# A change to a kernel

A Trainium2 kernel in raw Bass. Each change is traced through the code before it is run; then its result is given, and at the end why.

## The inputs

From the reference program:

~~~python
D_MODEL = 1024
BATCH = 1
SEQ = 256
DEPTH = 1
MEM_LEN = 256
DA_HEADS = 4
DA_QK_DIM = 64
DA_V_DIM = 2 * DA_QK_DIM
DA_QK_WIDTH = DA_HEADS * 2 * DA_QK_DIM
DA_WIDTH = DA_HEADS * DA_V_DIM
Q_BLOCK = 128
HG_HEADS = 4
HG_K = 128
HG_V = 128
HG_WIDTH = HG_HEADS * HG_K
HG_CHUNK = 64
CA_HEADS = 4
CA_DIM = 128
CA_WIDTH = CA_HEADS * CA_DIM
N_BRANCH = 3
IN_WIDTHS = (DA_QK_WIDTH, DA_QK_WIDTH, DA_WIDTH,
             HG_WIDTH, HG_WIDTH, HG_HEADS * HG_V, HG_HEADS * HG_V,
             CA_WIDTH, N_BRANCH * D_MODEL)
IN_TOTAL = sum(IN_WIDTHS)
N_EXPERTS = 16
N_GROUPS = 4
EXPERTS_PER_GROUP = N_EXPERTS // N_GROUPS
TOP_K = 2
D_EXPERT = 512
EPS = 1e-6
kernel_name = "hybrid_diffattn_hgrn2_memxattn_groupmoe"
_drawn_inputs = setup_inputs
def setup_inputs(seed: int = 0) -> dict:
    key = jax.random.key(seed)
    ks = jax.random.split(key, 20)
    f32 = jnp.float32
    D = D_MODEL
    n = lambda k, shape, s: jax.random.normal(k, shape, f32) * s
    return {
        "x": n(ks[0], (BATCH, SEQ, D), 1.0),
        "mem": n(ks[1], (BATCH, MEM_LEN, D), 1.0),
        "g_mix": 1.0 + n(ks[2], (DEPTH, D), 0.02),
        "w_in": n(ks[3], (DEPTH, D, IN_TOTAL), D ** -0.5),
        "da_lambda": n(ks[4], (DEPTH, 4, DA_QK_DIM), 0.1),
        "da_sub_g": 1.0 + n(ks[5], (DEPTH, DA_V_DIM), 0.02),
        "hg_lower_bounds": n(ks[6], (DEPTH, HG_WIDTH), 0.1),
        "hg_out_g": 1.0 + n(ks[7], (DEPTH, HG_V), 0.02),
        "g_mem": 1.0 + n(ks[8], (DEPTH, D), 0.02),
        "w_mem_kv": n(ks[9], (DEPTH, D, 2 * CA_WIDTH), D ** -0.5),
        "w_branch": n(ks[10], (DEPTH, N_BRANCH, DA_WIDTH, D), DA_WIDTH ** -0.5),
        "w_out": n(ks[11], (DEPTH, D, D), 0.5 * D ** -0.5),
        "g_ffn": 1.0 + n(ks[12], (DEPTH, D), 0.02),
        "w_router": n(ks[13], (D, N_EXPERTS), D ** -0.5),
        "router_bias": n(ks[14], (N_EXPERTS,), 0.01),
        "w_exp_gate": n(ks[15], (DEPTH, N_EXPERTS, D, D_EXPERT), D ** -0.5),
        "w_exp_up": n(ks[16], (DEPTH, N_EXPERTS, D, D_EXPERT), D ** -0.5),
        "w_exp_down": n(ks[17], (DEPTH, N_EXPERTS, D_EXPERT, D), 0.5 * D_EXPERT ** -0.5),
        "g_final": 1.0 + n(ks[18], (D,), 0.02),
    }
def setup_inputs(seed=0):
    import zlib
    import numpy as np
    out = dict(_drawn_inputs(seed))
    spreads = {}
    factors = {'da_lambda': 58.724,
     'hg_out_g': 20.341,
     'g_mem': 8.0,
     'g_final': 8.447,
     'da_sub_g': 5.471,
     'g_ffn': 3.359}
    for name, (base, spread) in spreads.items():
        noise = np.random.default_rng([zlib.crc32(name.encode()), seed]).standard_normal(out[name].shape)
        drawn = base * np.exp(spread * noise) if base else spread * noise
        out[name] = __import__('jax').numpy.asarray(drawn.astype(out[name].dtype))
    for name, factor in factors.items():
        out[name] = (out[name] * factor).astype(out[name].dtype)
    return out
~~~

## The kernel

This version passes the check below. Parts that the changes do not touch are left out, as marked.

~~~python
from contextlib import ExitStack
import concourse.bass as bass
from concourse import mybir
ALU = mybir.AluOpType
ACT = mybir.ActivationFunctionType
AX_X = mybir.AxisListType.X
F32 = mybir.dt.float32
F32R = mybir.dt.float32r
I32 = mybir.dt.int32
P = 128
SEQ = 256
TT = SEQ // P
D = 1024
KT = D // P
HEADS = 4
W = 512
WT = W // P
QK = 64
HALF = W
# ... lines 20 to 22 left out
N_EXPERTS = 16
PAIRS = N_EXPERTS // 2
GROUPS = 4
SLOTS = P // 2
ROUNDS = SEQ // SLOTS
SLOT = 4096
RING = 4
# ... lines 30 to 32 left out
IN_BLOCK = {"hg_f": 4, "hg_q": 3, "hg_i": 5, "hg_g": 6, "da_q": 0, "da_k": 1, "da_v": 2,
            "ca_q": 7, "gate_da0": 8, "gate_da1": 9, "gate_hg0": 10, "gate_hg1": 11,
            "gate_ca0": 12, "gate_ca1": 13}
UNITS = ["hg_f", "hg_q", "hg_i", "hg_g", "da_q", "da_k", "da_v", "mv", "mk", "ca_q",
         "gate_hg0", "gate_hg1", "gate_da0", "gate_da1", "gate_ca0", "w_hg", "gate_ca1",
         "w_da", "w_ca", "w_out0", "w_out1"]
NU = len(UNITS)
TURNED = {"hg_f", "hg_q", "da_q", "da_k", "mk", "ca_q"}
BRANCH = {"w_da": 0, "w_hg": 1, "w_ca": 2}
JOBS = []
# ... lines 43 to 50 left out
def side_work(job):
    work = []
# ... lines 53 to 56 left out
    if job in (11, 12):
# ... lines 58 to 66 left out
    if 13 <= job < 13 + HEADS:
        work.append(("ca_o", job - 13))
    if 12 <= job < 12 + HEADS:
        work.append(("ca_t", job - 12))
    if 11 <= job < 11 + HEADS:
# ... lines 72 to 77 stand in the diff
    chunks = [(n, q) for n in range(NJ) for q in range(PARTS[n])]
    done = 0
# ... lines 80 to 92 left out
def build(nc, x_in, mem_in, g_mix, w_in, da_lambda, da_sub_g, lower, out_g, g_mem, w_mem_kv,
          w_branch, w_out, g_ffn, w_router, router_bias, w_gate, w_up, w_down, g_final, out):
    with ExitStack() as ctx:
        def sem(name):
            return ctx.enter_context(nc.semaphore(name))
        bank = [ctx.enter_context(nc.psum_tensor(f"bank{i}", [P, 512], F32)) for i in range(8)]
        KIB = 256
        arena = ctx.enter_context(nc.sbuf_tensor("arena", [P, 207 * KIB + KIB // 2], F32))
        base = nc.sbuf_base - (207 * KIB + KIB // 2) * 4
        def at_(name, kib, *shape, dt=F32):
            return nc.alloc_sbuf_tensor_at(name, [P, *shape], dt, offset=base + int(kib * 1024))
# ... lines 104 to 106 left out
        act_hi = at_("act_hi", 72, KT, SEQ, dt=F32R)
        act_lo = at_("act_lo", 80, KT, SEQ, dt=F32R)
# ... lines 109 to 111 left out
        mem = at_("mem", 140, TT, D)
# ... lines 113 to 125 left out
        gain = at_("gain", 192, D)
# ... lines 127 to 129 left out
        ident = at_("ident", 200.5, P)
# ... lines 131 to 134 left out
        small = at_("small", 205.25, 160)
        wr = at_("wr", 205.875, KT, N_EXPERTS)
        bias_r = at_("bias_r", 206.375, N_EXPERTS)
        lower_t = at_("lower_t", 206.4375, HEADS)
        ints = at_("ints", 206.5, SLOTS, dt=I32)
        lam_in = at_("lam_in", 156, 4, QK)
        normed = at_("normed", 120, TT, D)
        mem_n = at_("mem_n", 128, TT, D)
        q_da = at_("q_da", 132, HEADS, SEQ)
        k_da = at_("k_da", 136, HEADS, SEQ)
        mem_hi = at_("mem_hi", 140, KT, SEQ, dt=F32R)
        mem_lo = at_("mem_lo", 120, KT, SEQ, dt=F32R)
        mk_t = at_("mk_t", 144, HEADS, SEQ)
        q_ca = at_("q_ca", 140, HEADS, SEQ)
        merged = at_("merged", 140, TT, D)
        o_hg = at_("o_hg", 148, TT, HEADS, P)
# ... lines 151 to 164 stand in the diff
        ones = p_da_t[:, P:2 * P]
        slot_no = p_da_t[:, 2 * P:2 * P + SLOTS]
        falling = p_da_t[:, 3 * P - N_EXPERTS:3 * P]
        route = p_da[:, :, :].rearrange("p m s -> p (m s)")
        PAD = N_EXPERTS + 2
        note = route[:, 320:580]
        def route_buf(n, cols=N_EXPERTS):
            return route[:, n * TT * PAD:(n + 1) * TT * PAD].rearrange("p (t e) -> p t e", t=TT)[:, :, 0:cols]
        score, hot, sel, msel, eq, hot1, comb, slot_of = (route_buf(i) for i in range(8))
        comb_p, slot_of_p = route_buf(6, PAD), route_buf(7, PAD)
        ss_x, v_x, y_x, n_x = (small[:, i:i + 2] for i in (0, 2, 4, 6))
        lam_c, nlam_c = small[:, 8:9], small[:, 9:10]
        lam_w = small[:, 10:16]
        mx = small[:, 16:24]
        sm = small[:, 24:32]
        ss_h, v_h, y_h, n_h = (small[:, i:i + 8] for i in (32, 40, 48, 56))
# ... lines 181 to 196 stand in the diff
        dve_step = sem("dve_step")
        act_step = sem("act_step")
        squares_done, normed_ready = sem("squares_done"), sem("normed_ready")
        turned_done, turned_read = sem("turned_done"), sem("turned_read")
        rest_read = sem("rest_read")
# ... lines 202 to 204 left out
        dve_read = sem("dve_read")
# ... lines 206 to 220 left out
        logits_done, logits_exp, hot_ready, rank_done, routed = (
            sem(n) for n in ("logits_done", "logits_exp", "hot_ready", "rank_done", "routed"))
# ... lines 223 to 230 left out
        out_ready, stored = sem("out_ready"), sem("stored")
        silu_ready, shifted = sem("silu_ready"), sem("shifted")
        def bcast(src, *dims):
            return src.partition_broadcast(P)
        def jobs_with(n):
            return 1 + max(i for i, (u, _) in enumerate(JOBS) if u == UNITS[n])
        def expert_slot(m):
# ... lines 238 to 244 stand in the diff
        def chunk_used_by(g):
            n = max(j for j in range(NJ) if sum(PARTS[:j]) <= g)
# ... lines 247 to 249 left out
        def chunk_of(n, q):
            u, half = JOBS[n]
            w = slot[UNITS.index(u) % RING][:, :].rearrange("p (k n) -> p k n", n=D if u in BRANCH else W)
            if u in TURNED:
                return w[:, :, q * P:(q + 1) * P], "p (k n) -> p k n", P
            if u in BRANCH:
                return w[:, 2 * q:2 * q + 2, half * HALF:(half + 1) * HALF], "p (k n) -> p k n", W
            return w[:, 2 * q:2 * q + 2, :], "p (k n) -> p k n", W
        def split_rest(eng, n, q):
            g = chunk_no(n, q)
            src, as_, width = chunk_of(n, q)
            eng.wait_ge(hi_ready, g + 1)
            eng.tensor_tensor(w_lo[g % 4][:, :].rearrange(as_, n=width), src,
                              w_hi[g % 4][:, :].bitcast(F32).rearrange(as_, n=width), ALU.subtract)\
               .then_inc(lo_ready[g % 2], 1)
# ... lines 265 to 267 left out
        def _(sp):
            w_in_v = w_in.rearrange("(k p) (b n) -> p b k n", p=P, n=W)
            w_kv_v = w_mem_kv.rearrange("(k p) (b n) -> p b k n", p=P, n=W)
# ... lines 271 to 279 stand in the diff
                if n >= RING:
                    sp.wait_ge(job_done, jobs_with(n - RING))
                if u in IN_BLOCK:
                    src = w_in_v[:, IN_BLOCK[u]]
                elif u in ("mk", "mv"):
                    src = w_kv_v[:, 0 if u == "mk" else 1]
                elif u in BRANCH:
                    src = w_branch[BRANCH[u]].rearrange("(k p) n -> p k n", p=P)
                else:
                    src = w_out_v[:, int(u[-1])]
                dst = slot[n % RING][:, :].rearrange("p (k n) -> p k n", n=src.shape[-1])
                sp.dma_start(dst, src).then_inc(slot_loaded[n % RING], 16)
            def load_quad(quad, first):
                for m in range(6 * QUAD):
                    pair, kind, e = m // 6, m % 6 // 2, m % 2
                    w = (w_gate, w_up, w_down)[kind]
                    s = expert_slot(m)
                    if isinstance(quad, int) and quad == 0 and m < 8:
                        if m == 0:
                            sp.wait_ge(job_done, jobs_with(UNITS.index("w_hg")))
                            sp.wait_ge(day_done, 2)
                            sp.wait_ge(cao_done, HEADS)
                        elif m < 6:
                            sp.wait_ge(job_done, jobs_with(UNITS.index(
                                {1: "w_da", 2: "w_ca", 4: "w_ca", 3: "w_out0", 0: "w_out1"}[s])))
                    else:
                        sp.wait_ge(unit_done, quad * 24 + (m + 1 - 8))
                    src = w[bass.ds((first + pair) * 2 + e, 1)].rearrange("a (k p) n -> p (a k) n", p=P)
# ... lines 308 to 322 left out
        def _(pool):
            steps = [0]
            def then(ins):
                steps[0] += 1
                ins.then_inc(pool_step, 1)
                pool.wait_ge(pool_step, steps[0])
            then(pool.memset(ident[:, :], 0.0))
            pool.affine_select(out=ident[:, :], in_=ident[:, :], compare_op=ALU.not_equal, fill=1.0, base=0,
                               pattern=[[-1, P]], channel_multiplier=1).then_inc(consts_made, 1)
            then(pool.memset(masks[:, :], 1.0))
            for l, m in enumerate(LEVELS[1:8]):
                v = masks[:, l * 64:(l + 1) * 64].rearrange("p (b j) -> p b j", j=m)
                then(pool.affine_select(out=v, in_=v, compare_op=ALU.is_ge, fill=0.0, base=0,
                                        pattern=[[-2 * m, 64 // m], [0, m]], channel_multiplier=1))
                then(pool.affine_select(out=v, in_=v, compare_op=ALU.is_ge, fill=0.0, base=m - 1,
                                        pattern=[[2 * m, 64 // m], [0, m]], channel_multiplier=-1))
# ... lines 339 to 344 left out
            pool.affine_select(out=distance[:, P:3 * P], in_=distance[:, P:3 * P], compare_op=ALU.is_ge,
                               fill=NEG, base=P, pattern=[[-1, SEQ]], channel_multiplier=1)\
                .then_inc(consts_made, 1)
            for q in (0, 2):
                split_rest(pool, 0, q)
            for what, n, q in ORDER:
# ... lines 351 to 364 stand in the diff
            def then(ins):
# ... lines 366 to 372 stand in the diff
                      (lower_t[:, :], lower.rearrange("l (h p) -> p (l h)", p=P)),
                      (wr[:, :, :], w_router.rearrange("(k p) n -> p k n", p=P))]
            for dst, src in smalls:
                act.dma_start(dst, src, allow_slow_non_contiguous=dst.shape[-1] == HEADS)\
                    .then_inc(small_loaded, 16)
            n_square = [0]
            def squares(src, loaded=None):
                for t in range(TT):
                    if loaded:
                        act.wait_ge(loaded[t], 16)
                    n_square[0] += 1
                    act.activation(tmp[:, :], src[:, t, :], ACT.Square, accum_out=ss_x[:, t:t + 1])\
                        .then_inc(squares_done, 1)
                    act.wait_ge(squares_done, n_square[0])
            def split_chunk(n, q):
# ... lines 388 to 413 stand in the diff
            copies = {"hg_i": v_hg, "da_q": q_da, "da_k": k_da, "da_v": v_da, "mk": mk_t, "mv": mv, "ca_q": q_ca}
            def read_job(n):
                u, _ = JOBS[n]
# ... lines 417 to 425 left out
                elif u in ("hg_q", "hg_g"):
                    if u == "hg_q":
                        act.wait_ge(normed_ready, 4)
# ... lines 429 to 434 left out
                else:
                    if u == "gate_ca1":
                        act.wait_ge(dve_read, 2)
# ... lines 438 to 440 left out
            for what, n, k in ORDER:
                if what == "split":
                    split_chunk(n, k)
                elif what == "read":
                    if n in ACT_JOBS:
                        read_job(n)
                    if JOBS[n][0].startswith("w_out"):
                        half = int(JOBS[n][0][-1])
                        act.wait_ge(dve_read, 7 + half)
                        for t in range(TT):
                            n_square[0] += 1
                            act.activation(tmp[:, 0:W], x[:, t, half * W:(half + 1) * W], ACT.Square,
                                           accum_out=ss_half[:, 2 * half + t:2 * half + t + 1])\
                                .then_inc(squares_done, 1)
                            act.wait_ge(squares_done, n_square[0])
                elif what == "turn_merge":
                    act.wait_ge(dao_done, HEADS)
                    act.dma_start(gain[:, :], bcast(g_ffn[0])).then_inc(gffn_loaded, 16)
                    for b in range(4):
                        round_turned(act_hi, 2 * b, 4 + b, 9 + b)
                elif what == "side":
# ... lines 462 to 468 stand in the diff
                                       ACT.Copy).then_inc(hgy_read, 1)
                    if kind == "da_s":
# ... lines 471 to 479 left out
                    if kind == "da_t":
                        act.wait_ge(dat_done, k + 1)
                        act.activation(p_da_t[:, :], bank[7][:, 0:384], ACT.Copy).then_inc(dat_read, 1)
                    if kind == "da_y":
                        act.wait_ge(day_done, k + 1)
                        act.activation(flat(y_hi[0])[:, k * 512:(k + 1) * 512], bank[4 + 2 * k][:, :],
                                       ACT.Copy).then_inc(day_read, 1)
# ... lines 487 to 495 left out
                    if kind == "ca_t":
                        act.wait_ge(cat_done, k + 1)
                        act.activation(flat(p_ca_t), bank[6][:, :], ACT.Copy).then_inc(cat_read, 1)
# ... lines 499 to 516 stand in the diff
                for c in range(2):
                    act.wait_ge(pick_done, g * 2 + (c + 1))
                    act.activation(picked[:, 4 * c:4 * c + 4, :],
                                   bank[6 + c][:, :].rearrange("p (k s) -> p k s", k=4),
                                   ACT.Copy).then_inc(pick_read, 1)
            def pair(r, p):
                i = r * PAIRS + p
                act.wait_ge(ct_done, i + 1)
                act.activation(hot_t[:, :], bank[4][:, 0:SEQ], ACT.Copy).then_inc(ct_read, 1)
                act.wait_ge(unit_done, i * 6 + 2)
                act.activation(sig[:, :], bank[0][:, :], ACT.Sigmoid).then_inc(gate_sig, 1)
                read_pick(r * (PAIRS + 1) + p + 1)
                act.wait_ge(a_done, i + 1)
                act.activation(a_t[:, :, :], bank[0][:, :].rearrange("p (a s) -> p a s", a=WT),
                               ACT.Copy).then_inc(a_read, 1)
# ... lines 532 to 552 left out
        def _(pe):
            pe.wait_ge(consts_made, 1)
            def turn(src, banks, first):
                last = None
                for b in banks:
                    for k in (2 * (b - first), 2 * (b - first) + 1):
                        for t in range(TT):
                            c = (k % 2) * SEQ + t * P
                            last = pe.transpose(bank[b][:, c:c + P], src[:, t, k * P:(k + 1) * P], ident[:, :])
                    last.then_inc(turned_done, 1)
# ... lines 563 to 706 left out
            def turn_merge():
                pe.wait_ge(day_rest, 2)
                pe.wait_ge(cao_rest, HEADS)
                for b in range(4):
                    if b % 2 == 0:
                        pe.wait_ge(merged_ready, 3 + b // 2)
                    for k in (2 * b, 2 * b + 1):
                        for t in range(TT):
                            c = (k % 2) * SEQ + t * P
# ... lines 716 to 721 stand in the diff
                elif what == "turn_merge":
                    turn_merge()
                elif what == "side":
                    kind = n
# ... lines 726 to 731 stand in the diff
                        hg_o(k)
                    elif kind == "hg_y":
# ... lines 734 to 753 left out
                    elif kind == "ca_s":
                        ca_s(k)
                    elif kind == "ca_t":
# ... lines 757 to 777 stand in the diff
                pe.wait_ge(hots_ready, g + 1)
                if not isinstance(g, int) or g > 0:
# ... lines 780 to 788 stand in the diff
                kn = KT if kind < 2 else WT
                ws = []
                for e in range(2):
                    m = 6 * j + 2 * kind + e
                    s = expert_slot(m)
                    pe.wait_ge(slot_loaded[s], expert_count(quad, m))
# ... lines 795 to 841 left out
            def round_(r):
                pick(r * (PAIRS + 1))
# ... lines 844 to 849 stand in the diff
            with pe.If(many > SLOTS):
                with pe.Fori(1, ROUNDS) as r:
                    round_(r)
        @block.vector
        def _(dve):
            steps = [0]
            def then(ins):
                steps[0] += 1
                ins.then_inc(dve_step, 1)
# ... lines 859 to 897 stand in the diff
            then(dve.tensor_reduce(lam_w[:, 0:2], prod, AX_X, ALU.add))
            dve.tensor_tensor(lb_w[:, 0:4], lower_t[:, :], lower_t[:, :], ALU.subtract).then_inc(lam_ready, 1)
            dve.wait_ge(lam_exp, 2)
            then(dve.tensor_tensor(lam_w[:, 4:5], lam_w[:, 2:3], lam_w[:, 3:4], ALU.subtract))
            then(dve.tensor_scalar(lam_c, lam_w[:, 4:5], LAM_INIT, None, ALU.add))
            then(dve.tensor_scalar(nlam_c, lam_c, -1.0, None, ALU.mult))
            then(dve.reciprocal(lb_w[:, 8:12], lb_w[:, 4:8]))
# ... lines 905 to 911 stand in the diff
                n = HEADS * SEQ // (2 * m)
                whole = source[:, 0:2 * n].rearrange("p (b r) -> p b r", r=2)
                left, right = (whole[:, :, i:i + 1].to_broadcast([P, n, m]) for i in range(2))
# ... lines 915 to 918 left out
            def job_work(n):
                u, half = JOBS[n]
                b = [bank[2 * (n % 2)], bank[2 * (n % 2) + 1]]
                if u in BRANCH:
# ... lines 923 to 925 left out
                    dve.wait_ge(act_read, ACT_JOBS.index(JOBS.index((f"gate_{name}{half}", 0))) + 1)
                    cols = slice(half * HALF, (half + 1) * HALF)
# ... lines 928 to 933 left out
                    last.then_inc(dve_read, 1)
                    dve.wait_ge(dve_read, n - sum(j < n for j in ACT_JOBS) + 1)
                    if name != "hg":
# ... lines 937 to 939 left out
                        dve.wait_ge(merged_ready, 2 * ["da", "ca"].index(name) + half + 1)
# ... lines 941 to 946 left out
                else:
# ... lines 948 to 955 left out
                    elif u == "hg_q":
# ... lines 957 to 960 left out
                        dve.engine_nop().then_inc(hg_ready, 1)
# ... lines 962 to 981 left out
            totals = {1: flat(f_t), 2: tot[:, :], 4: flat(cross), 8: tot[:, :], 16: flat(cross),
                      32: tot[:, :], 64: flat(cross), 128: tot[:, :]}
# ... lines 984 to 990 stand in the diff
                    if m == 0:
                        dve.wait_ge(consts_made, 2)
# ... lines 993 to 1008 left out
                    dve.engine_nop().then_inc(hg_ready, 1)
# ... lines 1010 to 1061 left out
                elif kind == "ca_o":
                    dve.wait_ge(cao_read, k + 1)
                    rest_of_y(2, slice(k * SEQ, (k + 1) * SEQ), bank[7][:, 0:SEQ]).then_inc(cao_rest, 1)
# ... lines 1065 to 1075 left out
            for what, n, k in ORDER:
# ... lines 1077 to 1080 left out
                elif what == "turn_merge":
                    for b in range(4):
                        rest_turned(act_hi, act_lo, 2 * b, 4 + b, 9 + b)
                elif what == "side":
# ... lines 1085 to 1102 stand in the diff
                                   ALU.add))
            sel_g = sel.rearrange("p t (g e) -> p t g e", g=GROUPS)
            duo = note[:, 0:TT * GROUPS * 6].rearrange("p (t g c) -> p t g c", t=TT, g=GROUPS)
            dve.tensor_tensor(duo[:, :, :, 0:3], sel_g[:, :, :, 0:3], sel_g[:, :, :, 1:4], ALU.add)
# ... lines 1107 to 1121 left out
            dve.tensor_tensor(hot, hot1, eq, ALU.add).then_inc(hot_ready, 1)
            dve.wait_ge(hot_ready, 1)
            then(dve.tensor_tensor(comb, score, hot, ALU.mult))
            both = note[:, 128:130]
            then(dve.tensor_reduce(both, comb, AX_X, ALU.add))
            then(dve.reciprocal(both, both))
# ... lines 1128 to 1137 stand in the diff
            def stage(g, p, picked_before, turned_before):
                shape = [P, TT, 2, SLOTS]
                s_v = hot_s.rearrange("p t (e s) -> p t e s", e=2)
                c_v = hot_c.rearrange("p t (e s) -> p t e s", e=2)
                cols = bass.ds(p * 2, 2)
# ... lines 1143 to 1145 left out
                dve.tensor_tensor(s_v, slot_no.unsqueeze(1).unsqueeze(1).to_broadcast(shape),
                                  slot_of_p[:, :, cols].unsqueeze(3).to_broadcast(shape), ALU.is_equal)\
                    .then_inc(hots_ready, 1)
# ... lines 1149 to 1155 stand in the diff
                g = r * (PAIRS + 1) + p
                stage(g + 1, p + 1, g * 2 + 2, i + 1)
# ... lines 1158 to 1162 left out
                for t in range(TT):
                    for c in range(2):
                        cols = slice(c * 512, (c + 1) * 512)
# ... lines 1166 to 1178 left out
            with dve.If(many > SLOTS):
                with dve.Fori(1, ROUNDS) as r:
                    dve.tensor_scalar(slot_of, slot_of, -float(SLOTS), None, ALU.add).then_inc(shifted, 1)
                    dve.wait_ge(shifted, r)
# ... lines 1183 to 1189 stand in the diff
_LAYER = {"w_in", "w_mem_kv", "w_branch", "w_out", "w_exp_gate", "w_exp_up", "w_exp_down"}
def kernel(**inputs):
# ... lines 1192 to 1207 left out
~~~

## The check

Each version is built for the chip and then run in the instruction-level simulator with its race detector on. The run must end, and the outputs must be finite and agree with the reference within bounds. A version can fail by a data race, a semaphore race, a deadlock, NaN or inf, wrong values, a read of memory that it has not written, or a refusal by the build. The simulator fills memory that was never written with NaN and refuses most reads of bytes that still belong to an earlier tile.

## Change 1, to the kernel above

~~~diff
--- before.py
+++ after.py
@@ -72,6 +72,8 @@
         work.append(("ca_s", job - 11))
     if job == 16:
         work += [("da_y", 0), ("da_y", 1)]
+    if JOBS[job][0] == "w_out0":
+        work += [("x2_t", 0), ("logits", 0)]
     return work
 def schedule():
     order = []
@@ -151,14 +153,16 @@
         p_ca_t = at_("p_ca_t", 170, TT, SEQ)
         y_hi = {b: at_(f"y{b}_hi", kib, HEADS, SEQ, dt=F32R) for b, kib in ((1, 164), (0, 188), (2, 184))}
         y_lo = {b: at_(f"y{b}_lo", kib, HEADS, SEQ, dt=F32R) for b, kib in ((1, 172), (0, 192), (2, 148))}
-        x2_t = at_("x2_t", 72, KT, SEQ)
-        xn = at_("xn", 120, TT, D)
+        x2_t = at_("x2_t", 128, KT, SEQ)
+        xg = at_("xg", 140, TT, D)
+        xn_hi = at_("xn_hi", 120, TT, D, dt=F32R)
+        xn_lo = at_("xn_lo", 80, TT, D, dt=F32R)
         picked = at_("picked", 128, KT, P)
         a_t = at_("a_t", 132, WT, P)
         sig = at_("sig", 134, W)
         down_s = at_("down_s", 136, D)
         act_s = at_("act_s", 184, W)
-        hot_s = at_("hot_s", 186, TT, P)
+        hot_s = at_("hot_s", 186, TT, P, dt=F32R)
         hot_c = at_("hot_c", 187, TT, P)
         hot_t = at_("hot_t", 188, SEQ)
         before = p_da_t[:, 0:P]
@@ -181,16 +185,21 @@
         lb_w = small[:, 64:80]
         ss_half = small[:, 80:84]
         warm = small[:, 84:85]
+        nscale = small[:, 86:88]
+        gain_t = [small[:, 112 + 8 * i:120 + 8 * i] for i in range(3)]
         mxc = small[:, 96:104]
         smc = small[:, 104:112]
         slot_loaded = [sem(f"slot{i}_loaded") for i in range(len(slot))]
         x_loaded = [sem(f"x{t}_loaded") for t in range(TT)]
+        first_loaded = [sem(f"first{q}_loaded") for q in range(4)]
         hi_ready = sem("hi_ready")
         lo_ready = [sem("lo_ready_pool"), sem("lo_ready_dve")]
         chunk_used = sem("chunk_used")
-        mem_loaded, gmix_loaded, gmem_loaded, gffn_loaded, gfin_loaded = (
-            sem(n) for n in ("mem_loaded", "gmix_loaded", "gmem_loaded",
-                             "gffn_loaded", "gfin_loaded"))
+        mem_loaded, gains_loaded, gffn_loaded, gfin_loaded = (
+            sem(n) for n in ("mem_loaded", "gains_loaded", "gffn_loaded", "gfin_loaded"))
+        warm_ready = sem("warm_ready")
+        root_ready = sem("root_ready")
+        xg_ready, xn_ready, xn_rest = sem("xg_ready"), sem("xn_ready"), sem("xn_rest")
         small_loaded = sem("small_loaded")
         consts_made = sem("consts_made")
         pool_step = sem("pool_step")
@@ -238,7 +247,7 @@
             return E_SLOTS[m % 8]
         def expert_count(quad, m):
             s = E_SLOTS[m % 8]
-            before_it = sum(n % RING == s for n in range(NU)) if s < RING else 0
+            before_it = sum(n % RING == s for n in range(1, NU)) if s < RING else 0
             return quad * 48 + 16 * (before_it + m // 8 + 1)
         def chunk_no(n, q):
             return sum(PARTS[:n]) + q
@@ -271,9 +280,14 @@
             w_out_v = w_out.rearrange("(k p) (b n) -> p b k n", p=P, n=W)
             for t in range(TT):
                 sp.dma_start(x[:, t, :], x_in[0, t * P:(t + 1) * P, :]).then_inc(x_loaded[t], 16)
+            for q in range(4):
+                part = chunk_of(0, q)[0]
+                sp.dma_start(part, w_in_v[:, IN_BLOCK[UNITS[0]], :, q * P:(q + 1) * P])\
+                    .then_inc(first_loaded[q], 16)
+            sp.wait_ge(small_loaded, 16 * 6)
             for n, u in enumerate(UNITS):
-                if n == 1:
-                    sp.wait_ge(small_loaded, 16 * 6)
+                if n == 0:
+                    continue
                 if n == 2:
                     sp.dma_start(mem[:, :, :], mem_in.rearrange("b (t p) d -> p (b t) d", p=P))\
                         .then_inc(mem_loaded, 16)
@@ -351,14 +365,29 @@
                 if what == "split" and chunk_no(n, q) % 2 == 0:
                     split_rest(pool, n, q)
             pool.wait_ge(dao_done, HEADS)
-            then(pool.iota(ints[:, 0:SLOTS], pattern=[[1, SLOTS]], base=0, channel_multiplier=0))
+            then(pool.iota(ints[:, 0:SLOTS], pattern=[[1, SLOTS]], base=1, channel_multiplier=0))
             then(pool.tensor_copy(slot_no, ints[:, 0:SLOTS]))
             then(pool.iota(ints[:, 0:N_EXPERTS], pattern=[[-1, N_EXPERTS]], base=N_EXPERTS, channel_multiplier=0))
             then(pool.tensor_copy(falling, ints[:, 0:N_EXPERTS]))
             then(pool.memset(ones, 1.0))
             then(pool.affine_select(out=before, in_=ones, compare_op=ALU.is_gt, fill=0.0, base=0,
                                     pattern=[[1, P]], channel_multiplier=-1))
-            pool.memset(route, -1.0).then_inc(consts_made, 1)
+            pool.memset(route, 0.0).then_inc(consts_made, 1)
+            pool.wait_ge(turned_done, 12)
+            pool.wait_ge(gffn_loaded, 16)
+            for half in range(2):
+                cols = slice(half * HALF, (half + 1) * HALF)
+                pool.wait_ge(dve_read, 7 + half)
+                pool.tensor_tensor(xg[:, :, cols], x[:, :, cols],
+                                   gain[:, cols].unsqueeze(1).to_broadcast([P, TT, HALF]), ALU.mult)\
+                    .then_inc(xg_ready, 1)
+            for t in range(TT):
+                pool.wait_ge(xn_ready, t + 1)
+                if t == 0:
+                    pool.wait_ge(xg_ready, 2)
+                then(pool.tensor_scalar(xg[:, t, :], xg[:, t, :], y_x[:, t:t + 1], None, ALU.mult))
+                pool.tensor_tensor(xn_lo[:, t, :], xg[:, t, :], xn_hi[:, t, :].bitcast(F32), ALU.subtract)\
+                    .then_inc(xn_rest, 1)
         @block.scalar
         def _(act):
             steps = [0]
@@ -366,7 +395,11 @@
                 steps[0] += 1
                 ins.then_inc(act_step, 1)
                 act.wait_ge(act_step, steps[0])
-            act.dma_start(gain[:, :], bcast(g_mix[0])).then_inc(gmix_loaded, 16)
+            for dst, g in zip(gain_t, (g_mix, g_mem, g_ffn)):
+                act.dma_start(dst, g.rearrange("l (k p) -> p (l k)", p=P), allow_slow_non_contiguous=True)\
+                    .then_inc(gains_loaded, 16)
+            act.wait_ge(warm_ready, 1)
+            act.activation(warm, warm, ACT.Sigmoid)
             smalls = [(sub_gain[:, :], bcast(da_sub_g[0])), (hg_gain[:, :], bcast(out_g[0])),
                       (bias_r[:, :], bcast(router_bias)),
                       (lam_in[:, :, :], bcast(da_lambda[0])),
@@ -388,26 +421,43 @@
                 g = chunk_no(n, q)
                 src, as_, width = chunk_of(n, q)
                 un = UNITS.index(JOBS[n][0])
-                act.wait_ge(slot_loaded[un % RING], 16 * (un // RING + 1))
+                if n == 0:
+                    act.wait_ge(first_loaded[q], 16)
+                else:
+                    act.wait_ge(slot_loaded[un % RING], 16 * (un // RING + (un % RING > 0)))
                 if g >= 4:
                     act.wait_ge(*chunk_used_by(g - 4))
                 act.activation(w_hi[g % 4][:, :].rearrange(as_, n=width), src, ACT.Copy).then_inc(hi_ready, 1)
-            def round_turned(dst, k0, b, count):
+            def round_turned(dst, k0, b, count, gains=None):
                 act.wait_ge(turned_done, count)
-                act.activation(dst[:, k0:k0 + 2, :], bank[b][:, :].rearrange("p (k s) -> p k s", k=2),
-                               ACT.Copy).then_inc(turned_read, 1)
+                if gains is None:
+                    last = act.activation(dst[:, k0:k0 + 2, :],
+                                          bank[b][:, :].rearrange("p (k s) -> p k s", k=2), ACT.Copy)
+                else:
+                    for k in range(2):
+                        last = act.activation(dst[:, k0 + k, :], bank[b][:, k * SEQ:(k + 1) * SEQ], ACT.Copy,
+                                              scale=gains[:, k0 + k:k0 + k + 1])
+                last.then_inc(turned_read, 1)
+            def norm_tile(src, dst, n):
+                act.wait_ge(root_ready, n)
+                act.activation(dst[:, 0, :], src[:, 0, :], ACT.Copy, scale=y_x[:, 0:1])\
+                    .then_inc(normed_ready, 1)
             squares(x, x_loaded)
-            for q in range(4):
-                split_chunk(0, q)
+            split_chunk(0, 0)
+            norm_tile(x, normed, 1)
+            split_chunk(0, 1)
+            act.wait_ge(gains_loaded, 16 * 3)
             for b in range(4):
-                round_turned(act_hi, 2 * b, b, b + 1)
+                round_turned(act_hi, 2 * b, b, b + 1, gain_t[0])
+            split_chunk(0, 2)
+            split_chunk(0, 3)
             act.wait_ge(lam_ready, 1)
             act.activation(lam_w[:, 2:4], lam_w[:, 0:2], ACT.Exp).then_inc(lam_exp, 1)
             act.activation(lb_w[:, 4:8], lb_w[:, 0:4], ACT.Exp).then_inc(lam_exp, 1)
+            act.wait_ge(mem_loaded, 16)
             act.wait_ge(normed_ready, 2)
-            act.dma_start(gain[:, :], bcast(g_mem[0])).then_inc(gmem_loaded, 16)
-            act.wait_ge(mem_loaded, 16)
             squares(mem)
+            norm_tile(mem, mem_n, 2)
             def halves(dst):
                 return [dst[:, 0:512], dst[:, 512:1024]]
             flat = lambda b: b[:, :, :].rearrange("p a s -> p (a s)")
@@ -462,7 +512,10 @@
                     kind = n
                     if kind == "mem_t":
                         for b in range(4):
-                            round_turned(mem_hi, 2 * b, 4 + b, 5 + b)
+                            round_turned(mem_hi, 2 * b, 4 + b, 5 + b, gain_t[1])
+                    if kind == "x2_t":
+                        for b in range(2):
+                            round_turned(x2_t, 2 * b, 4 + b, 13 + b, gain_t[2])
                     if kind == "hg_y":
                         act.wait_ge(hgy_done, k + 1)
                         act.activation(flat(y_hi[1])[:, k * 512:(k + 1) * 512], bank[4 + 2 * k][:, :],
@@ -499,18 +552,21 @@
                     if kind == "ca_o":
                         act.wait_ge(cao_done, k + 1)
                         act.activation(y_hi[2][:, k, :], bank[7][:, 0:SEQ], ACT.Copy).then_inc(cao_read, 1)
-            act.activation(warm, ss_half[:, 0:1], ACT.Exp, scale=-1.0)
+            act.activation(warm, warm, ACT.Exp)
             for b in range(2):
-                act.wait_ge(turned_done, 13 + 2 * b)
-                act.activation(x2_t[:, 4 * b:4 * b + 2, :],
-                               bank[4 + 2 * b][:, :].rearrange("p (k s) -> p k s", k=2),
-                               ACT.Copy).then_inc(turned_read, 1)
+                round_turned(x2_t, 4 + 2 * b, 6 + b, 15 + b, gain_t[2])
             act.wait_ge(logits_done, 1)
+            act.wait_ge(root_ready, 3)
             act.wait_ge(consts_made, 3)
-            act.activation(score, bank[0][:, 0:TT * N_EXPERTS].rearrange("p (t e) -> p t e", t=TT), ACT.Exp,
-                           scale=-1.0).then_inc(logits_exp, 1)
+            for t in range(TT):
+                act.activation(score[:, t, :], bank[t][:, 0:N_EXPERTS], ACT.Exp,
+                               scale=nscale[:, t:t + 1]).then_inc(logits_exp, 1)
+            act.wait_ge(xg_ready, 2)
+            for t in range(TT):
+                act.activation(xn_hi[:, t, :], xg[:, t, :], ACT.Copy, scale=y_x[:, t:t + 1])\
+                    .then_inc(xn_ready, 1)
             act.dma_start(gain[:, :], bcast(g_final)).then_inc(gfin_loaded, 16)
-            act.wait_ge(logits_exp, 1)
+            act.wait_ge(logits_exp, 2)
             act.sem_inc(a_read, 1)
             act.sem_inc(down_read, 2)
             def read_pick(g):
@@ -716,6 +772,24 @@
                             last = pe.transpose(bank[4 + b][:, c:c + P], merged[:, t, k * P:(k + 1) * P],
                                                 ident[:, :])
                     last.then_inc(turned_done, 1)
+            def turn_x2(half):
+                pe.wait_ge(dve_read, 7 + half)
+                for b in (2 * half, 2 * half + 1):
+                    for k in (2 * b, 2 * b + 1):
+                        for t in range(TT):
+                            c = (k % 2) * SEQ + t * P
+                            last = pe.transpose(bank[4 + b][:, c:c + P], x[:, t, k * P:(k + 1) * P],
+                                                ident[:, :])
+                    last.then_inc(turned_done, 1)
+            def logits(half):
+                pe.wait_ge(turned_read, 14 + 2 * half)
+                for t in range(TT):
+                    for k in range(4 * half, 4 * half + 4):
+                        last = pe.matmul(bank[t][:, 0:N_EXPERTS],
+                                         x2_t[:, k, t * P:(t + 1) * P], wr[:, k, :],
+                                         start=(k == 0), stop=(k == KT - 1))
+                if half == 1:
+                    last.then_inc(logits_done, 1)
             for what, n, k in ORDER:
                 if what == "part":
                     job_part(n, k)
@@ -726,6 +800,10 @@
                     if kind == "mem_t":
                         pe.wait_ge(normed_ready, 4)
                         turn(mem_n, range(4, 8), 4)
+                    elif kind == "x2_t":
+                        turn_x2(0)
+                    elif kind == "logits":
+                        logits(0)
                     elif kind == "hg_p":
                         hg_p(k)
                     elif kind == "hg_o":
@@ -757,21 +835,14 @@
                         ca_t(k)
                     elif kind == "ca_o":
                         ca_o(k)
-            pe.wait_ge(normed_ready, 6)
-            turn(xn, range(4, 8), 4)
-            pe.wait_ge(turned_read, 16)
-            for t in range(TT):
-                for k in range(KT):
-                    last = pe.matmul(bank[0][:, t * N_EXPERTS:(t + 1) * N_EXPERTS],
-                                     x2_t[:, k, t * P:(t + 1) * P], wr[:, k, :],
-                                     start=(k == 0), stop=(k == KT - 1))
-            last.then_inc(logits_done, 1)
+            turn_x2(1)
+            logits(1)
             pe.wait_ge(hot_ready, 1)
             pe.wait_ge(consts_made, 3)
-            rk = [bank[1][:, i * N_EXPERTS:(i + 1) * N_EXPERTS] for i in range(3)]
+            rk = [bank[1][:, 0:N_EXPERTS], bank[1][:, N_EXPERTS:2 * N_EXPERTS], bank[0][:, 0:N_EXPERTS]]
             pe.matmul(rk[0], before, hot[:, 0, :], start=True, stop=True)
             pe.matmul(rk[1], before, hot[:, 1, :], start=True, stop=False)
-            pe.matmul(rk[1], ones, hot[:, 0, :], start=False, stop=True)
+            pe.matmul(rk[1], ones, hot[:, 0, :], start=False, stop=True).then_inc(rank_done, 1)
             pe.matmul(rk[2], ones, hot[:, 0, :], start=True, stop=False)
             pe.matmul(rk[2], ones, hot[:, 1, :], start=False, stop=True).then_inc(rank_done, 1)
             def pick(g):
@@ -780,9 +851,11 @@
                     pe.wait_ge(pick_read, g * 2)
                 for k in range(KT):
                     for t in range(TT):
-                        last = pe.matmul(bank[6 + k // 4][:, (k % 4) * P:(k % 4 + 1) * P],
-                                         xn[:, t, k * P:(k + 1) * P], hot_s[:, t, :],
-                                         start=(t == 0), stop=(t == TT - 1))
+                        dst = bank[6 + k // 4][:, (k % 4) * P:(k % 4 + 1) * P]
+                        pe.matmul(dst, xn_hi[:, t, k * P:(k + 1) * P], hot_s[:, t, :],
+                                  start=(t == 0), stop=False)
+                        last = pe.matmul(dst, xn_lo[:, t, k * P:(k + 1) * P], hot_s[:, t, :],
+                                         start=False, stop=(t == TT - 1))
                     if k % 4 == 3:
                         last.then_inc(pick_done, 1)
             def expert_mm(b, lhs, kind, quad, j, cols=slice(0, W)):
@@ -844,6 +917,7 @@
                 with pe.Fori(0, PAIRS // QUAD) as q:
                     for j in range(QUAD):
                         pair(r, q, j)
+            pe.wait_ge(xn_rest, 2)
             round_(0)
             pe.wait_ge(routed, 1)
             many = pe.value_load(ints[0:1, 0:1])
@@ -859,39 +933,44 @@
                 dve.wait_ge(dve_step, steps[0])
             def flat(b):
                 return b[:, :, :].rearrange("p a s -> p (a s)")
-            def root(ss, v, y, n, width):
+            def root(ss, v, y, n, width, ready=None):
                 then(dve.tensor_scalar(v, ss, 1.0 / width, EPS, ALU.mult, ALU.add))
                 then(dve.tensor_scalar(y.bitcast(I32), v.bitcast(I32), 1, None, ALU.logical_shift_right))
                 then(dve.tensor_scalar(y.bitcast(I32), y.bitcast(I32), -1.0, float(0x5f3759df), ALU.mult,
                                        ALU.add))
-                for _ in range(4):
+                for i in range(3):
                     then(dve.tensor_tensor(n, y, y, ALU.mult))
                     then(dve.scalar_tensor_tensor(n, n, -0.5, v, ALU.mult, ALU.mult))
                     then(dve.scalar_tensor_tensor(y, n, 1.5, y, ALU.add, ALU.mult))
-            def norm(src, dst, n, loaded, ready):
+                if ready is not None:
+                    dve.engine_nop().then_inc(ready, 1)
+            def norm_tile(src, dst, n):
                 dve.wait_ge(squares_done, n)
-                root(ss_x, v_x, y_x, n_x, D)
-                dve.wait_ge(loaded, 16)
-                for t in range(TT):
-                    dve.scalar_tensor_tensor(dst[:, t, :], src[:, t, :], y_x[:, t:t + 1], gain[:, :],
-                                             ALU.mult, ALU.mult).then_inc(ready, 1)
-            def turned(dst, b, count):
-                dve.wait_ge(turned_done, count)
-                k = 2 * (b % 4)
-                dve.tensor_copy(dst[:, k:k + 2, :], bank[b][:, :].rearrange("p (k s) -> p k s", k=2))\
-                    .then_inc(turned_read, 1)
-            def rest_turned(hi, lo, k0, b, count):
+                root(ss_x, v_x, y_x, n_x, D, root_ready)
+                dve.tensor_scalar(dst[:, 1, :], src[:, 1, :], y_x[:, 1:2], None, ALU.mult)\
+                    .then_inc(normed_ready, 1)
+            def rest_turned(hi, lo, k0, b, count, gains=None):
                 dve.wait_ge(turned_read, count)
-                dve.tensor_tensor(lo[:, k0:k0 + 2, :], bank[b][:, :].rearrange("p (k s) -> p k s", k=2),
-                                  hi[:, k0:k0 + 2, :].bitcast(F32), ALU.subtract).then_inc(rest_read, 1)
+                if gains is None:
+                    last = dve.tensor_tensor(lo[:, k0:k0 + 2, :],
+                                             bank[b][:, :].rearrange("p (k s) -> p k s", k=2),
+                                             hi[:, k0:k0 + 2, :].bitcast(F32), ALU.subtract)
+                else:
+                    for k in range(2):
+                        last = dve.scalar_tensor_tensor(lo[:, k0 + k, :], bank[b][:, k * SEQ:(k + 1) * SEQ],
+                                                        gains[:, k0 + k:k0 + k + 1],
+                                                        hi[:, k0 + k, :].bitcast(F32), ALU.mult, ALU.subtract)
+                last.then_inc(rest_read, 1)
             def rest_of_y(branch, cols, src):
                 return dve.tensor_tensor(flat(y_lo[branch])[:, cols], src,
                                          flat(y_hi[branch])[:, cols].bitcast(F32), ALU.subtract)
-            norm(x, normed, 2, gmix_loaded, normed_ready)
-            for q in (1, 3):
-                split_rest(dve, 0, q)
+            dve.memset(warm, 0.0).then_inc(warm_ready, 1)
+            norm_tile(x, normed, 2)
+            split_rest(dve, 0, 1)
+            dve.wait_ge(gains_loaded, 16 * 3)
             for b in range(4):
-                rest_turned(act_hi, act_lo, 2 * b, b, b + 1)
+                rest_turned(act_hi, act_lo, 2 * b, b, b + 1, gain_t[0])
+            split_rest(dve, 0, 3)
             dve.wait_ge(small_loaded, 16 * 6)
             prod = p_da[:, 0, 0:2 * QK].rearrange("p (a q) -> p a q", a=2)
             then(dve.tensor_tensor(prod, lam_in[:, 0:4:2, :], lam_in[:, 1:4:2, :], ALU.mult))
@@ -905,7 +984,8 @@
             then(dve.tensor_tensor(lb_w[:, 12:16], lb_w[:, 4:8], lb_w[:, 8:12], ALU.mult))
             then(dve.tensor_tensor(lb_w[:, 0:4], lb_w[:, 12:16], lb_w[:, 12:16], ALU.subtract))
             then(dve.tensor_scalar(lb_w[:, 4:8], lb_w[:, 0:4], -1.0, 1.0, ALU.mult, ALU.add))
-            norm(mem, mem_n, 4, gmem_loaded, normed_ready)
+            dve.wait_ge(normed_ready, 2)
+            norm_tile(mem, mem_n, 4)
             def pairs(buf, m):
                 return flat(buf).rearrange("p (b r j) -> p b r j", r=2, j=m)
             def double(m, source, target):
@@ -984,7 +1064,7 @@
             def side(kind, k):
                 if kind == "mem_t":
                     for b in range(4):
-                        rest_turned(mem_hi, mem_lo, 2 * b, 4 + b, 5 + b)
+                        rest_turned(mem_hi, mem_lo, 2 * b, 4 + b, 5 + b, gain_t[1])
                 elif kind == "hg_p":
                     m = LEVELS[k]
                     dve.wait_ge(hgp_done, k + 1)
@@ -1085,18 +1165,18 @@
                     side(n, k)
             dve.wait_ge(squares_done, 8)
             then(dve.tensor_tensor(ss_x, ss_half[:, 0:2], ss_half[:, 2:4], ALU.add))
-            norm(x, xn, 8, gffn_loaded, normed_ready)
-            turned(x2_t, 5, 14)
-            turned(x2_t, 7, 16)
+            root(ss_x, v_x, y_x, n_x, D)
+            dve.tensor_scalar(nscale, y_x, -1.0, None, ALU.mult).then_inc(root_ready, 1)
             def first_max(src, width, dst):
                 top = note[:, 128:130]
                 then(dve.tensor_reduce(top, src, AX_X, ALU.max))
-                then(dve.tensor_tensor(dst, src, top.unsqueeze(2).to_broadcast([P, TT, width]), ALU.is_equal))
-                order = falling[:, 0:width].unsqueeze(1).to_broadcast([P, TT, width])
-                then(dve.tensor_tensor(dst, dst, order, ALU.mult))
+                for t in range(TT):
+                    last = dve.scalar_tensor_tensor(dst[:, t, :], src[:, t, :], top[:, t:t + 1],
+                                                    falling[:, 0:width], ALU.is_equal, ALU.mult)
+                then(last)
                 then(dve.tensor_reduce(top, dst, AX_X, ALU.max))
                 then(dve.tensor_tensor(dst, dst, top.unsqueeze(2).to_broadcast([P, TT, width]), ALU.is_equal))
-            dve.wait_ge(logits_exp, 1)
+            dve.wait_ge(logits_exp, 2)
             then(dve.tensor_scalar(score, score, 1.0, None, ALU.add))
             then(dve.reciprocal(score, score))
             then(dve.tensor_tensor(sel, score, bias_r[:, :].unsqueeze(1).to_broadcast([P, TT, N_EXPERTS]),
@@ -1128,10 +1208,9 @@
             then(dve.tensor_tensor(comb, comb, both.unsqueeze(2).to_broadcast([P, TT, N_EXPERTS]), ALU.mult))
             dve.wait_ge(rank_done, 1)
             rank = bank[1][:, 0:TT * N_EXPERTS].rearrange("p (t e) -> p t e", t=TT)
-            then(dve.tensor_scalar(slot_of, rank, 1.0, None, ALU.add))
-            then(dve.tensor_tensor(slot_of, slot_of, hot, ALU.mult))
-            then(dve.tensor_scalar(slot_of, slot_of, -1.0, None, ALU.add))
-            then(dve.reduce_max(note[:, 130:131], bank[1][:, 2 * N_EXPERTS:3 * N_EXPERTS], AX_X))
+            then(dve.scalar_tensor_tensor(slot_of, rank, 1.0, hot, ALU.add, ALU.mult))
+            dve.wait_ge(rank_done, 2)
+            then(dve.reduce_max(note[:, 130:131], bank[0][:, 0:N_EXPERTS], AX_X))
             dve.tensor_copy(ints[:, 0:1], note[:, 130:131]).then_inc(routed, 1)
             dve.engine_nop().then_inc(expert_act, 1)
             dve.engine_nop().then_inc(scat_read, 1)
@@ -1149,7 +1228,7 @@
                 dve.wait_ge(hots_ready, g + 1)
                 if turned_before is not None:
                     dve.wait_ge(ct_done, turned_before)
-                dve.tensor_tensor(c_v, s_v, comb_p[:, :, cols].unsqueeze(3).to_broadcast(shape), ALU.mult)\
+                dve.tensor_tensor(c_v, s_v.bitcast(F32), comb_p[:, :, cols].unsqueeze(3).to_broadcast(shape), ALU.mult)\
                     .then_inc(hotc_ready, 1)
             def pair(r, p):
                 i = r * PAIRS + p
@@ -1183,7 +1262,12 @@
                     round_(r)
             dve.wait_ge(scat_read, 4 * PAIRS + 1)
             dve.engine_nop().then_inc(residual_ready, 1)
-            norm(x, merged, 10, gfin_loaded, out_ready)
+            dve.wait_ge(squares_done, 10)
+            root(ss_x, v_x, y_x, n_x, D)
+            dve.wait_ge(gfin_loaded, 16)
+            for t in range(TT):
+                dve.scalar_tensor_tensor(merged[:, t, :], x[:, t, :], y_x[:, t:t + 1], gain[:, :],
+                                         ALU.mult, ALU.mult).then_inc(out_ready, 1)
 _INS = ["x", "mem", "g_mix", "w_in", "da_lambda", "da_sub_g", "hg_lower_bounds", "hg_out_g", "g_mem",
         "w_mem_kv", "w_branch", "w_out", "g_ffn", "w_router", "router_bias", "w_exp_gate", "w_exp_up",
         "w_exp_down", "g_final"]
~~~

### Trace

1. Diff, in order.
   - `side_work`: x2_t and logits are added to w_out0.
   - Buffers: x2_t moves to 128, xg is at 140, xn_hi at 120, xn_lo at 80, and hot_s becomes F32R. `small` gains nscale 86:88 and gain_t 112:136.
   - Semaphores: first_loaded, gains_loaded, warm_ready, root_ready, xg_ready, xn_ready and xn_rest are new. `expert_count` skips unit 0.
   - SP loads unit 0 in four parts.
   - Pool: slot numbers start at 1, route is zeroed, xg and xn_lo are made.
   - ACT: gains as scales, tile 0 of each norm, per-tile exp, xn_hi.
   - PE: x2 transposes in halves, logits in banks 0 and 1, rank totals in bank 0, pick from hi and lo.
   - DVE: three Newton steps, tile 1, fused gains, fused slot_of, final norm inline.

2. Weight counts. Slot 0 serves units 0, 4, 8, 12, 16 and 20. Unit 0 now counts on `first_loaded`, so unit 4 needs 16·1 and unit 20 needs 16·5. `un // RING + (un % RING > 0)` gives 1 and 5. Unit 5 in slot 1 gives 2, as loaded. Slot 0's `before_it` is 5, so its first expert waits for 96, which is six loads.

3. Startup. Can ACT and SP wait on each other? SP waits for `small_loaded` 96 after x and all four parts. ACT waits only for `warm_ready`, DVE's first instruction, and then issues the six small DMAs. Nothing closes a circle. `gains_loaded` carries three DMAs and is waited at the full 48.

4. First norm. ACT incs `squares_done` to 2. DVE runs `root`, then `root_ready` becomes 1. ACT scales tile 0 and DVE tile 1, one `normed_ready` each. The value 2 needs both. For mem, ACT has `act.wait_ge(normed_ready, 2)` before `squares(mem)` overwrites ss_x, and DVE has the same wait before its second root overwrites y_x, which ACT reads. Neither third increment can precede the first two. PE's wait on the first turn is left out; the mem turn waits for 4, which needs all four.

5. Order of splits. ACT does chunks 0 and 1, the four turned banks, then chunks 2 and 3. Pool waits for `hi_ready` 3 on chunk 2. DVE does chunk 1, the four rests, then chunk 3. The turned banks need only transposes of normed, so no loop forms from the printed waits.

6. Gain algebra. After transposition, partition p of column block k is feature 128k+p, and gain_t holds exactly `p (l k)`. ACT writes round(bank·g). DVE writes bank·g − hi with one PSUM input, an SBUF scalar and an SBUF input. Both are consistent. Three Newton steps from a few percent error reach fp32 rounding. gain_t ends at column 136 of 160, clear of mxc and smc, which end at 112.

7. x2 counts. `turned_done` is 12 after merge. Half 0 raises 13 and 14 in banks 4 and 5, half 1 raises 15 and 16 in banks 6 and 7. ACT waits for 13+b and then 15+b on the same banks. `turned_read` goes 12 to 14 to 16, and logits waits for 14 and 16. Are banks 4 and 5 still being read from merge? `turn_x2(0)` waits for `dve_read` 7, a DVE increment following that engine's rest_turned work. The Trainium skill's PSUM page calls the VectorE queue strict FIFO.

8. Does `turn_x2(0)` deadlock? It needs w_out0's DVE read. The body of `schedule()` is left out, so whether the side items follow that job's last part is unseen. The printed lines show no circle: PE needs only DVE's read, and ACT's x2_t needs only the transposes.

9. Open groups in banks 0 and 1. Eighteen single jobs and three branches of two halves make 24, if JOBS has one entry per half as the names suggest. Then w_out0 is job 22 on banks 0 and 1, and w_out1 is 23 on banks 2 and 3. Logits start in banks 0 and 1 after `dve_read` 7, one group per bank, with start only at k=0. The Trainium skill's PSUM page says a start clears that bank's bits alone, so w_out1 leaves the partial logits whole.

10. Space. x2_t half 0 takes 128–132, half 1 132–136. q_da and mem_n are finished attention and memory inputs. picked at 128 and a_t at 132 are written by ACT after its `logits_done` wait. xg takes merged's 140–148 after `turned_done` 12. xn_lo takes act_lo's 80–88, and its write needs xn_ready, which follows logits_done, which PE reaches after w_out1's matmuls. xn_hi at 120 comes after the same wait. Expert slot addresses are left out.

11. gain buffer. Pool waits for `gffn_loaded`. ACT reloads it with g_final only after `xg_ready` 2. DVE's last norm waits for `gfin_loaded`.

12. xg in place. Pool overwrites xg[:, t] after `xn_ready` t+1, so ACT's read of that tile is complete. The multiply is waited through `then`, and the subtract then forms x·g·y − hi. PE waits for `xn_rest` 2, which also covers xn_hi through Pool's waits. The later write of merged follows the picks. The two multiplies round on different engines, but a last-bit difference is harmless.

13. Scores. root_ready reaches 1, 2 and 3, the third from nscale. Exp of −y·logit per token partition equals the old argument. Two increments are matched by `logits_exp` 2 on ACT and DVE.

14. Ranks. rk0 and rk1 fill bank 1, columns 0:32, and rk2 bank 0. DVE may read bank 1 after `rank_done` 1 while PE writes bank 0, a different bank. Could PE's first gate matmul hit bank 0 during `reduce_max`? pick first waits for `hots_ready` 1, raised by a DVE stage issued after that reduction and its wait. The race does not form.

15. Slots. (rank+1)·hot is 0 for an unchosen expert, and slot_no spans 1..64. Pads are 0 and never match. A later round subtracts 64: 65 becomes 1 and 0 turns negative. Equality is exact.

16. Pick. xn_hi, xn_lo and hot_s are all F32R. The hot_c product reads through a same-width bitcast. Each column group runs start, add, add, stop without another start between. first_max writes two tiles and signals on the second, behind the first in DVE's FIFO; operand widths match.

17. Weighing. No printed line yields a certain fault. The riskiest new access is the logits group held open in banks 0 and 1 during w_out1, closed by `pe.wait_ge(dve_read, 7 + half)` and the bank parity. The remaining risk lies in the unseen schedule and hidden buffers. The forecast is a pass.

Verdict before the run: it passes the check (chance of passing: 77 in 100).

### Result

The version passed the check.

## Why change 1 passed

A near version failed with a data race:

~~~text
PsumBankConflict: PSUM bank conflict (core 0): DVE READ(bank1) and the earlier PE WRITE(bank1) both use PSUM bank 1, partitions 0-31, and nothing orders them: the earlier instruction is PE instruction #1549 and engine DVE is only synchronized with PE instructions through #1547.
Prior Instruction I-3227 :  PE Matmult out=[dt.float32@bank1_set+32:[[512, 128], [1, 16]]] in=[dt.float32@p_da_85_set+54:[[768, 128], [1, 16]], dt.float32@p_da_t_86_set+128:[[384, 128], [1, 128]]] start_tensor_calc=False stop_tensor_calc=True tile_size=(128, 128) tile_position=(0, 0)  update:S[rank_done]++1
[cut]
~~~

From that version to this one:

~~~diff
--- before.py
+++ after.py
@@ -840,5 +840,5 @@
             pe.wait_ge(hot_ready, 1)
             pe.wait_ge(consts_made, 3)
-            rk = [bank[1][:, i * N_EXPERTS:(i + 1) * N_EXPERTS] for i in range(3)]
+            rk = [bank[1][:, 0:N_EXPERTS], bank[1][:, N_EXPERTS:2 * N_EXPERTS], bank[0][:, 0:N_EXPERTS]]
             pe.matmul(rk[0], before, hot[:, 0, :], start=True, stop=True)
             pe.matmul(rk[1], before, hot[:, 1, :], start=True, stop=False)
@@ -1211,5 +1211,5 @@
             then(dve.scalar_tensor_tensor(slot_of, rank, 1.0, hot, ALU.add, ALU.mult))
             dve.wait_ge(rank_done, 2)
-            then(dve.reduce_max(note[:, 130:131], bank[1][:, 2 * N_EXPERTS:3 * N_EXPERTS], AX_X))
+            then(dve.reduce_max(note[:, 130:131], bank[0][:, 0:N_EXPERTS], AX_X))
             dve.tensor_copy(ints[:, 0:1], note[:, 130:131]).then_inc(routed, 1)
             dve.engine_nop().then_inc(expert_act, 1)
~~~

The easiest place to break is the early release of the ranks. The change adds a `rank_done` increment after `rk[1]`, so DVE's `dve.wait_ge(rank_done, 1)` lets it read `rank` from `bank[1][:, 0:TT * N_EXPERTS]` while PE still runs the two `rk[2]` matmuls. What keeps this right is `rk[2]` being `bank[0][:, 0:N_EXPERTS]`. DVE reads it only after `dve.wait_ge(rank_done, 2)`.

The near version left `rk[2]` in bank 1. Its message names a PE write at `bank1_set+32`, the third group of 16 columns, with `update:S[rank_done]++1`. PE is known to DVE only through #1547, while the write is #1549. The reader is likely the fused `slot_of` read, since the DVE instruction is cut off. The columns are disjoint, yet the bank and partitions are shared.

The rule comes from the message and from the Trainium skill's PSUM page, which requires ordering by bank and quadrant, not by address. By that page an overlap on the chip raises a collision error and mostly corrupts the read; not run here.

In the kernel before the change, the only `rank_done` increment followed the last `rk[2]` matmul, so sharing bank 1 was safe. Bank 0 is free by then: PE waits for `hot_ready`, which follows both score activations through `logits_exp` 2.

The trace in hindsight. The forecast was right. Step 14 decided it: it placed `rk[0]` and `rk[1]` in bank 1 columns 0:32, `rk[2]` in bank 0, and tied the read of bank 1 to `rank_done` 1. It also closed the next use of bank 0 through `hots_ready` 1. Steps 4, 8, 9 and 10 leaned on left-out lines: the PE wait before the first turn, the body of `schedule()`, the `JOBS` list and the expert slot addresses. The pass settles for the checker that the new side items cause no deadlock and that neither the open logits groups nor the moved buffers collide; for the chip it settles nothing.

To carry over. When a semaphore increment is moved ahead of the last matmuls of a group, check which PSUM bank those later matmuls write: a reader released early, where nothing orders it and those matmuls, must use another bank or quadrant, since disjoint columns do not help.
